# A change to a kernel

A Trainium2 kernel in raw Bass. Each change is traced through the code before it is run; then its result is given, and at the end why.

## The inputs

From the reference program:

~~~python
D_MODEL = 1024
BATCH = 1
SEQ = 1024
DEPTH = 2
DEC_BATCH = 8
DEC_SEQ = 1
PAST_LEN = 2048
PAGE_SIZE = 128
N_A = DEPTH // 2
N_B = DEPTH - N_A
GLA_HEADS = 4
GLA_DK = D_MODEL // 2 // GLA_HEADS
GLA_DV = (3 * D_MODEL // 4) // GLA_HEADS
GLA_QK = GLA_HEADS * GLA_DK
GLA_V = GLA_HEADS * GLA_DV
GLA_RANK = 16
GLA_TAU = 16.0
GLA_CHUNK = 64
HEAD_DIM = 64
DIL_KV_HEADS = 4
DIL_PAIRS = ((128, 1), (512, 4), (2048, 16))
N_GROUPS = len(DIL_PAIRS)
WIN_MAX = max(w for w, _ in DIL_PAIRS)
B_Q = N_GROUPS * DIL_KV_HEADS * HEAD_DIM
B_KV = DIL_KV_HEADS * HEAD_DIM
MEM_TOKENS = 256
MEM_HEADS = 4
MEM_Q = MEM_HEADS * HEAD_DIM
A_SPLITS = [GLA_QK, 2 * GLA_QK, 2 * GLA_QK + GLA_V, 2 * GLA_QK + 2 * GLA_V,
            2 * GLA_QK + 2 * GLA_V + GLA_RANK]
A_IN = 2 * GLA_QK + 2 * GLA_V + GLA_RANK + MEM_Q
A_OUT = GLA_V + MEM_Q
B_IN = B_Q + MEM_Q
B_OUT = B_KV + MEM_Q
D_FF = -(-8 * D_MODEL // (3 * 256)) * 256
ROPE_THETA = 10000.0
EPS = 1e-6
def setup_inputs(seed: int = 0) -> dict:
    key = jax.random.key(seed)
    ks = iter(jax.random.split(key, 32))
    def nrm(shape, scale):
        return jax.random.normal(next(ks), shape, jnp.float32) * scale
    def gain(shape):
        return 1.0 + nrm(shape, 0.05)
    win_rows = min(WIN_MAX, PAST_LEN)
    return {
        "x_prompt": nrm((BATCH, SEQ, D_MODEL), 1.0),
        "x_sample": nrm((DEC_BATCH, DEC_SEQ, D_MODEL), 1.0),
        "state_gla": nrm((N_A, DEC_BATCH, GLA_HEADS, GLA_DK, GLA_DV), 0.5),
        "cache_win_k": nrm((DEC_BATCH, win_rows, DIL_KV_HEADS, HEAD_DIM), 1.0),
        "cache_win_v": nrm((DEC_BATCH, win_rows, DIL_KV_HEADS, HEAD_DIM), 1.0),
        "cache_mem_k": nrm((DEPTH, DEC_BATCH, MEM_TOKENS, MEM_HEADS, HEAD_DIM), 1.0),
        "cache_mem_v": nrm((DEPTH, DEC_BATCH, MEM_TOKENS, MEM_HEADS, HEAD_DIM), 1.0),
        "mem_prompt": nrm((BATCH, MEM_TOKENS, D_MODEL), 1.0),
        "norm1": gain((DEPTH, D_MODEL)),
        "norm2": gain((DEPTH, D_MODEL)),
        "a_w_in": nrm((N_A, D_MODEL, A_IN), D_MODEL ** -0.5),
        "a_w_gate2": nrm((N_A, GLA_RANK, GLA_QK), GLA_RANK ** -0.5),
        "a_b_gate": nrm((N_A, GLA_QK), 0.1),
        "a_g_onorm": gain((N_A, GLA_DV)),
        "a_w_out": nrm((N_A, A_OUT, D_MODEL), A_OUT ** -0.5),
        "kv_norm": gain((D_MODEL,)),
        "w_kv": nrm((D_MODEL, 2 * B_KV), D_MODEL ** -0.5),
        "g_k": gain((HEAD_DIM,)),
        "b_w_in": nrm((N_B, D_MODEL, B_IN), D_MODEL ** -0.5),
        "b_g_q": gain((N_B, HEAD_DIM)),
        "b_w_out": nrm((N_B, B_OUT, D_MODEL), B_OUT ** -0.5),
        "mem_norm": gain((DEPTH, D_MODEL)),
        "w_mem_kv": nrm((DEPTH, D_MODEL, 2 * MEM_Q), D_MODEL ** -0.5),
        "g_mem_q": gain((DEPTH, HEAD_DIM)),
        "g_mem_k": gain((DEPTH, HEAD_DIM)),
        "w_ffn_gu": nrm((DEPTH, D_MODEL, 2 * D_FF), D_MODEL ** -0.5),
        "w_ffn_down": nrm((DEPTH, D_FF, D_MODEL), D_FF ** -0.5),
    }
def setup_inputs(seed=0):
    import zlib
    import numpy as np
    out = dict(_drawn_inputs(seed))
    spreads = {}
    factors = {'b_g_q': 8.0, 'g_mem_q': 8.0}
    for name, (base, spread) in spreads.items():
        noise = np.random.default_rng([zlib.crc32(name.encode()), seed]).standard_normal(out[name].shape)
        drawn = base * np.exp(spread * noise) if base else spread * noise
        out[name] = __import__('jax').numpy.asarray(drawn.astype(out[name].dtype))
    for name, factor in factors.items():
        out[name] = (out[name] * factor).astype(out[name].dtype)
    return out
~~~

## The kernel

This version passes the check below. Parts that the changes do not touch are left out, as marked.

~~~python
from contextlib import ExitStack
import numpy as np
import concourse.bass as bass
from concourse import mybir
F32 = mybir.dt.float32
F32R = mybir.dt.float32r
BF16 = mybir.dt.bfloat16
U8 = mybir.dt.uint8
ACT = mybir.ActivationFunctionType
ALU = mybir.AluOpType
AX = mybir.AxisListType
P = 128
D = 1024
KT = D // P
SEQ, NB = 1024, 8
T = SEQ + NB
CH = T // 3
NCH = 3
MEM = 256
HD = 64
H = 4
# ... lines 22 to 46 left out
def chunk(c):
    return slice(c * CH, (c + 1) * CH)
# ... lines 49 to 80 left out
    before = {0: blk - 1 if blk >= 1 else None, 1: blk - 4 if blk >= 4 else None, 2: None}[g]
# ... lines 82 to 88 left out
def trunk_program(nc, x_d, mem_d, w_d, cst_d, lvl_d, tri_d, gain_d, gate2_d, rope_d, state_d,
# ... lines 90 to 92 left out
    with ctx:
        def at(name, shape, offset, dt=F32):
# ... lines 95 to 104 left out
        O_X = O_W + 36864
# ... lines 106 to 121 left out
        O_L = O_C + 18144
# ... lines 123 to 131 left out
        o_a = at("o_a", [P, 6, T], O_L)
        O_V = O_L + 8 * ROW
# ... lines 134 to 146 left out
        v3 = at("v3", [P, 3, NBLK, 6 * HD], O_X + 16384)
# ... lines 148 to 179 left out
        g_rows = [at("g_rows", [P, 2, T], O_X + 20480), at("g_rows3", [P, 2, T], O_V)]
# ... lines 181 to 237 left out
        s_gland, s_gsmp, s_osq, s_osum, s_oln, s_ors, s_onm, s_y, s_chi, s_clo = (sem(n) for n in (
# ... lines 239 to 307 left out
        halves_of = (slice(0, HD), slice(HD, P))
        def norm_half(n, half):
            return 2 * n + half
# ... lines 311 to 317 left out
        def _(sp):
# ... lines 319 to 330 left out
            def gates_in(hh):
                half = slice(HD * (hh % 2), HD * (hh % 2) + HD)
                rows = g_rows[hh // 3]
                sp.dma_start(rows[:, 0], g_spill[:, hh]).then_inc(s_gland, 16)
                sp.dma_start(rows[half, 1], g_spill[half, 4 + hh // 2]).then_inc(s_gland, 16)
# ... lines 336 to 343 left out
            sp.wait_ge(s_y, 1)
            gates_in(1)
            sp.wait_ge(s_sn, 8)
            sp.dma_start(sstate_d[0], st_ring[:, 0]).then_inc(s_sout, 16)
            sp.wait_ge(s_so, 1)
            sp.wait_ge(s_sout, 16)
            sp.dma_start(st_ring[:, 0], state_d[2]).then_inc(s_sin, 16)
            sp.wait_ge(s_y, 2)
            gates_in(2)
            sp.wait_ge(s_sn, 16)
            sp.dma_start(sstate_d[1], st_ring[:, 1]).then_inc(s_sout, 16)
            sp.wait_ge(s_so, 2)
            sp.wait_ge(s_sout, 32)
            sp.wait_ge(s_sin, 48)
            sp.dma_start(st_ring[:, 1], state_d[3]).then_inc(s_sin, 16)
            for hh in range(2, H):
                sp.wait_ge(s_sn, 8 * (hh + 1))
                sp.dma_start(sstate_d[hh], st_ring[:, hh % 2]).then_inc(s_sout, 16)
            sp.wait_ge(s_go, H)
            gates_in(3)
            for u in range(U_AOUT + 3, U_AOUT + 5):
                load_unit(u)
            load_groups((U_AOUT + 5) // WSLOT, NUNIT // WSLOT)
            for u in range(NUNIT // WSLOT * WSLOT, NUNIT):
                sp.wait_ge(s_wlo, u + 1 - WSLOT)
                sp.dma_start(w_raw[:, u % WSLOT], w_d[u]).then_inc(s_w[u % WSLOT], 16)
        @block.gpsimd
        def _(pool):
            def split(s, landed, made, used):
                pool.wait_ge(s_w[s], landed)
                if used is not None:
                    pool.wait_ge(s_wused, used)
                nc.gpsimd.tensor_tensor(w_hi[:, s], w_raw[:, s], zero[:].broadcast_to([P, 1024]), ALU.add).then_inc(s_whi, 1)
                pool.wait_ge(s_whi, made)
                nc.gpsimd.tensor_tensor(w_lo[:, s], w_raw[:, s], w_hi[:, s].bitcast(F32), ALU.subtract).then_inc(s_wlo, 1)
            pool.wait_ge(s_gain, 16)
            nc.gpsimd.memset(zero[:], 0.0).then_inc(s_zero, 1)
            pool.wait_ge(s_zero, 1)
            for s in range(WSLOT):
                split(s, 16, s + 1, None)
            def split_unit(u):
                split(u % WSLOT, 16 * (u // WSLOT + 1), u + 1, u + 1 - WSLOT)
            G_GLA = (U_AOUT - 1) // WSLOT
            with pool.Fori(1, G_GLA) as g:
                for s in range(WSLOT):
                    split(s, 16 * g + 16, WSLOT * g + (s + 1), WSLOT * g + (s + 1 - WSLOT))
            split_unit(U_AOUT - 1)
            pool.wait_ge(s_wused, U_AIN + NA_IN)
            nc.gpsimd.tensor_copy(sel8[:].rearrange("p (j r) -> p j r", j=4), ident[0:NB, :].rearrange("p (r j) -> p j r", j=4)).then_inc(s_prep, 1)
            nc.gpsimd.memset(k_wide[:], 0.0).then_inc(s_prep, 1)
            def widened(wide, rows):
                for m in range(2):
                    v = wide[:]
                    nc.gpsimd.tensor_copy(bass.AP(v.tensor, v.offset + P * m + m, [[2 * P * H, P], [2 * P, H], [32, 4]]),
                                          rows[:, :, SEQ + 4 * m:SEQ + 4 * m + 4]).then_inc(s_prep, 1)
            for hh in range(H):
                b_cum = b_cums[hh % 2]
                for l in range(NSTEP):
                    n = NSTEP * hh + l
                    if l == NLEV:
                        continue
                    if l == 0:
                        pool.wait_ge(s_bc, NBLK * (hh + 1))
                    if hh == 0 and l == 2:
                        pool.wait_ge(s_prep, SP_KEYS_CLEAR)
                        widened(k_wide, k_a)
                    if hh == 1 and l == 0:
                        pool.wait_ge(s_dpok, 1)
                        nc.gpsimd.memset(q_one[:], 0.0).then_inc(s_prep, 1)
                    if hh == 1 and l == 1:
                        pool.wait_ge(s_prep, SP_QUERIES_CLEAR)
                        widened(q_one, q_a)
                    if n >= 3:
                        pool.wait_ge(s_mu, n - 2)
                    if l < NLEV:
                        s = 2 ** l
                        lo_, hi_ = halves(b_cum[:], s)
                        dlo, dhi = halves(dec[:, n % 3], s)
                        ref = lo_[:, :, s - 1:s].broadcast_to(list(lo_.shape))
                        nc.gpsimd.tensor_tensor(dlo, ref, lo_, ALU.subtract)
                        nc.gpsimd.tensor_tensor(dhi, hi_, ref, ALU.subtract).then_inc(s_df, 1)
                    else:
# ... lines 426 to 431 stand in the diff
            pool.wait_ge(s_sx, SX_OUTS)
            for u in range(U_AOUT, U_AOUT + 2):
                split_unit(u)
            with pool.Fori((U_AOUT + 2) // WSLOT, U_KV // WSLOT) as g:
                for s in range(WSLOT):
                    split(s, 16 * g + 16, WSLOT * g + (s + 1), WSLOT * g + (s + 1 - WSLOT))
            for t in range(NB_IN):
                u = U_KV + t
                g0 = G_KV if t in B_K or t in B_V else G_N1 + KT
                pool.wait_ge(s_w[u % WSLOT], 16 * (u // WSLOT + 1))
                rows = w_raw[:, u % WSLOT].rearrange("p (k m) -> p k m", k=KT)
                nc.gpsimd.tensor_tensor(rows, rows, gain[:, g0:g0 + KT].unsqueeze(2).broadcast_to([P, KT, P]), ALU.mult).then_inc(s_wg, 1)
                pool.wait_ge(s_wg, t + 1)
                split(u % WSLOT, 16 * (u // WSLOT + 1), u + 1, u + 1 - WSLOT)
            pool.wait_ge(s_wused, U_KV + NB_IN)
            pool.wait_ge(s_rok, ROPE_K)
            for t in range(2):
                nc.gpsimd.tensor_copy(kp[:, 0, t].rearrange("p (n r m) -> p n r m", n=2, r=4),
                                      k_b[:, t, 0:SEQ].rearrange("p (n m r) -> p n r m", n=2, r=4)).then_inc(s_kp, 1)
            for t in range(2):
                nc.gpsimd.tensor_copy(kp[:, 1, t].rearrange("p (c m) -> p c m", c=8),
                                      k_b[:, t, 0:SEQ].rearrange("p (m c) -> p c m", c=8)).then_inc(s_kp, 1)
            nc.gpsimd.memset(pw_blk[:], 0.0).then_inc(s_wpz, 1)
            nc.gpsimd.memset(v3[:].rearrange("p g n (t x e) -> p (g n t) x e", t=2, e=HD)[:, :, 1], 1.0).then_inc(s_ones3, 1)
            with pool.Fori((U_KV + NB_IN) // WSLOT, NUNIT // WSLOT) as g:
                for s in range(WSLOT):
                    split(s, 16 * g + 16, WSLOT * g + (s + 1), WSLOT * g + (s + 1 - WSLOT))
            for u in range(NUNIT // WSLOT * WSLOT, NUNIT):
                split(u % WSLOT, 16 * (u // WSLOT + 1), u + 1, u + 1 - WSLOT)
        @block.tensor
        def _(pe):
            def product(out, parts, middle=None):
                n = len(parts)
                for i, (wh, wl, xh, xl) in enumerate(parts):
                    if middle and i == n // 2:
                        pe.wait_ge(*middle)
                    pe.matmul(out, wh, xh, start=(i == 0), stop=False)
                    pe.matmul(out, wh, xl, start=False, stop=False)
                    mm = pe.matmul(out, wl, xh, start=False, stop=(i == n - 1))
                return mm
            def tile_parts(s, cols, nk=KT, base=0, row=0):
                def w(t, k):
                    return t[:, s, base + k * P:base + (k + 1) * P]
                return [(w(w_hi, k), w(w_lo, k), x_hi[:, row + k, cols], x_lo[:, row + k, cols]) for k in range(nk)]
            def norm_sum(n, nk, width):
                pe.wait_ge(s_fold, n + 1)
                if n >= 2:
                    pe.wait_ge(s_ln, n - 1)
                for k in range(nk):
                    src = sq[:, k, 0:width] if nk > 1 else sq[:, (n - 1) % NCH, 0:width]
                    mm = pe.matmul(banks[6 + n % 2][:, 0:width], ones, src, start=(k == 0), stop=(k == nk - 1))
                mm.then_inc(s_sum, 1)
            def head_sum(i, width):
                pe.wait_ge(s_hsq, i + 1)
                if i >= 1:
                    pe.wait_ge(s_hln, i)
                pe.matmul(banks[6][:, 0:width], head_ones, hsq[:, i % 2, 0:width], start=True, stop=True).then_inc(s_hsum, 1)
            def mem_tile(t):
                pe.wait_ge(s_wlo, U_MEM + t + 1)
                if t == 0:
                    pe.wait_ge(s_ml0, 1)
                if t == 4:
                    pe.wait_ge(s_lo, 1)
                if t >= 6:
                    pe.wait_ge(s_ev, t - 5)
                li, c0 = t // 4, T - 2 * MEM
                mm = product(banks[t % 6][:, 0:MEM], tile_parts((U_MEM + t) % WSLOT, slice(c0 + li * MEM, c0 + (li + 1) * MEM)))
                mm.then_inc(s_wused, 1)
            pe.wait_ge(s_cst, 16)
            norm_sum(0, 2, MEM)
            for t in range(8):
                mem_tile(t)
                if t == 2:
                    norm_sum(NORM_A1, 2, CH)
                if t == 5:
                    norm_sum(NORM_A1 + 1, 2, CH)
            def mem_attention(L, mq, n):
                if n in MEM_AT[L]:
                    i = MEM_AT[L].index(n)
                    a = NBLK * L + i
# ... lines 512 to 528 left out
                if n - 4 in MEM_AT[L]:
# ... lines 530 to 534 left out
                    for r in range(2):
                        for kt in range(2):
                            for par in range(2):
                                j, head = 2 * par + r, 2 * r + par
                                mm = pe.matmul(banks[5][halves_of[par], r * P:(r + 1) * P], mv_t[:, L, kt, head * HD:(head + 1) * HD],
# ... lines 540 to 624 left out
            def level_scores(hh, l):
# ... lines 626 to 632 left out
                for b in range(NBLK):
                    cols = slice(b * P, (b + 1) * P)
                    out = pair[b // 4][:, (b % 4) * P:(b % 4 + 1) * P]
                    if l < NLEV:
                        mm = pe.matmul(out, dqk[:, n % 2, cols], dqk[:, n % 2, cols], start=True, stop=True)
                    elif l == NLEV:
                        mm = pe.matmul(out, k_a[:, hh, cols], q_a[:, hh, cols], start=True, stop=True)
                    else:
                        mm = pe.transpose(out, dqk[:, n % 2, cols], ident)
# ... lines 642 to 654 left out
            def outs(hh):
                half = slice(HD * (hh % 2), HD * (hh % 2) + HD)
                pe.wait_ge(s_cp, NBLK * (hh + 1))
                pe.wait_ge(s_st, NBLK * (hh + 1))
                for b in range(NBLK):
                    cols = slice((b % 4) * P, (b % 4 + 1) * P)
                    for e0, e1, out in ((0, P, banks[4 + b // 4][:, cols]), (P, DV, banks[6 + b // 4][half, cols])):
# ... lines 662 to 665 left out
            def out_sums(hh, b):
                half = slice(HD * (hh % 2), HD * (hh % 2) + HD)
                cols = slice(512 * b, 512 * b + 512)
# ... lines 669 to 677 left out
                pe.matmul(bk[:], ones, o_sq[:, 0, cols], start=True, stop=False)
                pe.matmul(bk[:], ones[half], o_sq[half, 1, cols], start=False, stop=True).then_inc(s_osum, 1)
# ... lines 680 to 691 left out
            def sample_updates(r):
# ... lines 693 to 697 left out
                for m in range(2):
                    for j in range(4):
                        rows = slice(32 * j, 32 * j + 32)
# ... lines 701 to 744 left out
            for hh in range(H):
                half = slice(HD * (hh % 2), HD * (hh % 2) + HD)
                c0 = (hh // 2) * P
                pe.transpose(banks[0][:, hh * P:(hh + 1) * P], v_one[:, hh * DV:hh * DV + P], ident)
                mm = pe.matmul(banks[1][half, c0:c0 + P], v_one[:, hh * DV + P:(hh + 1) * DV], ident, start=True, stop=True)
# ... lines 750 to 773 left out
            def swiglu(L, norm, u0, ev0, next_norm):
# ... lines 775 to 777 left out
                def step(j, first=False, last=False):
                    order = [(q, c) for q in range(4) for c in range(NCH)]
                    if first:
                        order = [(q, c) for c in range(NCH) for q in range(2)] + order[6:]
                    for q, c in order:
                        s = (u0 + q) % WSLOT
                        if c == 0 or first:
                            pe.wait_ge(s_wlo, u0 + q + 1 if first else 6 * j + (u0 + q + 1))
                        middle = None
                        if first and q < 2:
                            pe.wait_ge(s_lo, norm_half(norm + c, 0))
                            middle = s_lo, norm_half(norm + c, 1)
                        if q >= 2:
                            sem_, at_ = ((s_sil, s_hid)[q % 2], 6 * JFF * L + c + 1)
                            pe.wait_ge(sem_, at_ if first else 6 * j + at_)
                        elif not first:
# ... lines 794 to 797 left out
                    pe.wait_ge(s_wlo, u0 + 6 if first else 6 * j + (u0 + 6))
                    for c in range(NCH):
                        at_ = 6 * JFF * L + 3 + c + 1
                        pe.wait_ge(s_hlo, at_ if first else 6 * j + at_)
                        for m in range(KT):
                            n = KT * c + m
                            if n < 6:
                                sem_, at_ = (s_sil if n < 3 else s_hid, 6 * JFF * L + 3 + n % 3 + 1)
                                pe.wait_ge(sem_, at_ if first else 6 * j + at_)
                            else:
                                at_ = 24 * JFF * L + n - 5
                                pe.wait_ge(s_down, at_ if first else 24 * j + at_)
                            cols = slice(m * P, (m + 1) * P)
                            mm = product(banks[n % 6][:, 0:CH], [(w_hi[:, sd[f], cols], w_lo[:, sd[f], cols], hid_hi[:, f, chunk(c)],
# ... lines 812 to 818 left out
                step(0, first=True)
# ... lines 820 to 974 left out
            def value_products(pair, w):
# ... lines 976 to 983 left out
                for x in range(2):
                    for m, blk in enumerate(qs):
                        e0 = 3 * HD * pair + HD * x
                        lhs = v3[:, g, blk - back, e0:e0 + P]
                        rhs = pw[:, i % 2, x, m]
                        if g == 2:
                            for b in range(2):
                                mm = pe.matmul(banks[4 + 2 * x + b][:, blk::8], lhs, rhs[:, HD * b:HD * b + HD], start=(w == 0 and m == 0),
# ... lines 992 to 1011 left out
        def _(act):
# ... lines 1013 to 1031 left out
            def norm_hi(n, dst):
                for half in range(2):
                    act.wait_ge(s_xt, norm_half(n, half))
                    k = slice(HK * half, HK * (half + 1))
# ... lines 1036 to 1040 left out
            def head_rstd(i, width):
# ... lines 1042 to 1044 left out
                rstd_of(banks[6][:, 0:width], rstd[:, i % 2, 0:width], 1.0 / HD, s_hln, s_hrs, i)
# ... lines 1046 to 1071 left out
            def mem_attention(L, n):
                if n in MEM_AT[L]:
# ... lines 1074 to 1077 left out
                    for par in range(2):
                        for r in range(2):
                            j = 2 * par + r
                            op = nc.scalar.activation(mem_pr[L][:, j], banks[3 + par][:, r * MEM:(r + 1) * MEM], ACT.Exp,
                                                      scale=HD ** -0.5, bias=nbias[:, j:j + 1], accum_out=psums[:, j:j + 1])
# ... lines 1083 to 1091 left out
            def mem_samples(L, part):
                bk, dp, dst4, p_blk = mem_bk, dps[L], dst4s[L], p_blks[L]
                if part == 0:
                    act.wait_ge(s_dnb, 2 * L + 2)
                    nc.scalar.activation(dp[:], bk, ACT.Exp, scale=HD ** -0.5, bias=dst4[:, 1:2], accum_out=dst4[:, 2:3]).then_inc(s_dpe, 1)
# ... lines 1097 to 1184 left out
            def outs_kept(hh):
                half = slice(HD * (hh % 2), HD * (hh % 2) + HD)
# ... lines 1187 to 1190 left out
                for b in range(2):
                    cols = slice(512 * b, 512 * b + 512)
                    nc.scalar.activation(o_sq[:, 0, cols], banks[4 + b][:], ACT.Square)
                    nc.scalar.activation(o_sq[half, 1, cols], banks[6 + b][half], ACT.Square).then_inc(s_osq, 1)
                    nc.scalar.activation(o_a[:, hh, cols], banks[4 + b][:], ACT.Copy, scale=gain[:, G_ON:G_ON + 1]).then_inc(s_oe, 1)
                    nc.scalar.activation(o_a[half, 4 + hh // 2, cols], banks[6 + b][half], ACT.Copy, scale=gain[half, G_ON + 1:G_ON + 2]).then_inc(s_oe, 1)
            def out_logs(hh, b):
                act.wait_ge(s_osum, 2 * hh + b + 1)
                if hh >= 1 and b == 0:
                    act.wait_ge(s_y, hh)
# ... lines 1201 to 1263 left out
            def mix_hi(rows, cols, src):
                nc.scalar.activation(x_hi[:, rows, cols], src, ACT.Copy).then_inc(s_chi, 1)
            every = slice(0, T)
            act.wait_ge(s_ss, NSTEP * H)
            act.wait_ge(s_y, H - 1)
            mix_hi(slice(6, 8), every, mq_a[:])
            act.wait_ge(s_sy, 1)
            mix_hi(slice(0, 3), every, o_a[:, 0:3])
            mix_hi(slice(4, 5), every, o_a[:, 4:5])
# ... lines 1273 to 1282 left out
            for c in range(NCH):
                act.wait_ge(s_y, H - 1 + (1 if c == 0 else 2))
                nc.scalar.activation(x_hi[:, 3:6:2, chunk(c)], o_a[:, 3:6:2, chunk(c)], ACT.Copy).then_inc(s_chi, 1)
# ... lines 1286 to 1303 left out
            def swiglu(L, norm, u0, mm0):
                norm_after_residual(norm)
                def step(j, first=False):
                    def at_(base, k):
                        return base if first else k * j + base
                    for f in range(2):
                        for c in range(NCH):
                            if c < NCH - 1:
                                act.wait_ge(s_mm, at_(mm0 + (2 * c + 1 if first and f == 0 else 4 * f + c + 1), MM_FF))
# ... lines 1313 to 1315 left out
                            if done > 0 or not first:
# ... lines 1317 to 1321 left out
                step(0, first=True)
# ... lines 1323 to 1380 left out
            nc.scalar.activation(pd[:], banks[6][:, 0:3 * NWIN].rearrange("p (g m) -> p g m", g=3), ACT.Exp, scale=HD ** -0.5,
# ... lines 1382 to 1386 left out
            for i in range(12):
                g, b = i // 4, i % 4
                act.wait_ge(s_v3t, i + 1)
                nc.scalar.activation(v3[:, g, 2 * b:2 * b + 2].rearrange("p n (t x e) -> p (n t) x e", t=2, e=HD)[:, :, 0::2],
                                     banks[4 + i % 2][:].rearrange("p (n x e) -> p n x e", n=4, e=HD), ACT.Copy).then_inc(s_v3, 1)
# ... lines 1392 to 1399 left out
            for i in range(2 * NW):
# ... lines 1401 to 1405 left out
                for x in range(2):
                    nc.scalar.activation(pw[:, i % 2, x, 0:n], banks[2 * (i % 2) + x][:, 0:n * P].rearrange("p (n m) -> p n m", n=n), ACT.Exp,
                                         scale=HD ** -0.5).then_inc(s_we, 1)
# ... lines 1409 to 1427 left out
        def _(dve):
# ... lines 1429 to 1434 left out
            def norm_apply(n, src, g0, rs, dst, done=s_xt):
                w = src.shape[2]
                dve.wait_ge(s_rs, n + 1)
                for k in range(KT):
                    op = nc.vector.scalar_tensor_tensor(out=dst[:, k], in0=src[:, k], scalar=gain[:, g0 + k:g0 + k + 1],
                                                        in1=rs[:, n % 2, 0:w], op0=ALU.mult, op1=ALU.mult)
# ... lines 1441 to 1443 left out
            def norm_lo(n, dst, hi, src):
                for half in range(2 if n else 1):
                    k = slice(HK * half, HK * (half + 1)) if n else slice(0, KT)
                    dve.wait_ge(s_hi, norm_half(n, half) if n else 1)
# ... lines 1448 to 1454 left out
            def head_apply(i, src, g, dst):
                dve.wait_ge(s_hrs, i + 1)
                nc.vector.scalar_tensor_tensor(out=dst, in0=src, scalar=gain[:, g:g + 1], in1=rstd[:, i % 2, 0:src.shape[1]],
                                               op0=ALU.mult, op1=ALU.mult).then_inc(s_hn, 1)
# ... lines 1459 to 1463 left out
            first, second = slice(T - 2 * MEM, T - MEM), slice(T - MEM, T)
            dve.wait_ge(s_mh0, 1)
            nc.vector.tensor_tensor(x_lo[:, :, first], mem_xt[:, 0], x_hi[:, :, first].bitcast(F32), ALU.subtract).then_inc(s_ml0, 1)
# ... lines 1467 to 1476 left out
            def mem_attention(L, mq, n):
                if n in MEM_AT[L]:
# ... lines 1479 to 1487 left out
                    nc.vector.tensor_scalar(nbias, nmax, HD ** -0.5, None, ALU.mult).then_inc(s_nb, 1)
                if n - 1 in MEM_AT[L]:
# ... lines 1490 to 1495 left out
                    for j in range(H):
                        op = nc.vector.tensor_scalar(mem_pr[L][:, j], mem_pr[L][:, j], rsums[:, j:j + 1], None, ALU.mult)
# ... lines 1498 to 1502 left out
            def cumulate(hh):
# ... lines 1504 to 1509 left out
                for b in range(NBLK):
                    cols = slice(b * P, (b + 1) * P)
                    nc.vector.tensor_tensor_scan(b_cums[hh % 2][:, cols], ones, z[:, cols], 0.0, ALU.mult, ALU.add).then_inc(s_bc, 1)
# ... lines 1513 to 1533 left out
            def mem_samples(L, mq, part):
                bk, q_blk, p_blk, dp, dst4 = mem_bk, q_blks[L], p_blks[L], dps[L], dst4s[L]
                if part == 0:
# ... lines 1537 to 1539 left out
                    for t in range(2):
                        for par in range(2):
                            blk = q_blk[halves_of[par], t]
                            diag = bass.AP(blk.tensor, blk.offset + 2 * t + par, [[2 * NB * 32, HD], [36, NB]])
                            nc.vector.tensor_copy(diag, mq[halves_of[par], t, SEQ:T]).then_inc(s_qb, 1)
                if part == 1:
# ... lines 1546 to 1548 left out
                    nc.vector.tensor_scalar(dst4[:, 1:2], dst4[:, 0:1], HD ** -0.5, None, ALU.mult).then_inc(s_dnb, 1)
                if part == 2:
                    dve.wait_ge(s_dpe, L + 1)
                    nc.vector.reciprocal(dst4[:, 3:4], dst4[:, 2:3]).then_inc(s_dra, 1)
                    dve.wait_ge(s_dra, L + 1)
                    nc.vector.tensor_scalar(dp[:], dp[:], dst4[:, 3:4], None, ALU.mult).then_inc(s_dpn, 1)
                if part == 3:
                    dve.wait_ge(s_dpo, 2 * L + 1)
                    nc.vector.tensor_tensor(dp[:], bk, smp_head.rearrange("p t m -> p (t m)"), ALU.mult).then_inc(s_dpn, 1)
                if part == 4:
                    dve.wait_ge(s_dpo, 2 * L + 2)
                    nc.vector.tensor_copy(mq[:, :, SEQ:T], bk[:, 0:2 * NB].rearrange("p (t b) -> p t b", t=2)).then_inc(s_dpok, 1)
            dve.wait_ge(s_lvl_in, 16)
            nc.vector.tensor_copy(lvl[:], lvl_raw[:]).then_inc(s_lvl, 1)
            dve.wait_ge(s_wused, U_AIN + NA_IN)
            for hh in range(2):
                nc.vector.memset(s_accs[hh][:], 0.0).then_inc(s_sz, 1)
            def decayed(hh, l):
                n = NSTEP * hh + l
                dve.wait_ge(s_ex, n + 1)
                if l == NLEV:
                    dve.wait_ge(*((s_go, hh) if hh >= 1 else (s_dpo, 1)))
                    nc.vector.tensor_tensor(q_dec[:], q_a[:, hh, 0:SEQ], dec[:, n % 3], ALU.mult).then_inc(s_mu, 1)
                    return
                if n >= 2:
                    dve.wait_ge(s_ss, n - 1)
                if l == NLEV + 1:
                    nc.vector.tensor_tensor(dqk[:, n % 2], k_a[:, hh, 0:SEQ], dec[:, n % 3], ALU.mult).then_inc(s_mu, 1)
                    return
                s = 2 ** l
                elo, ehi = halves(dec[:, n % 3], s)
                xlo, xhi = halves(dqk[:, n % 2], s)
                nc.vector.tensor_tensor(xlo, halves(k_a[:, hh, 0:SEQ], s)[0], elo, ALU.mult)
                nc.vector.tensor_tensor(xhi, halves(q_a[:, hh, 0:SEQ], s)[1], ehi, ALU.mult).then_inc(s_mu, 1)
            def keep(hh, l):
                n = NSTEP * hh + l
                dve.wait_ge(s_ss, n + 1)
                if l == 0 and hh >= 2:
                    dve.wait_ge(s_go, hh - 1)
                if l == 0:
                    dve.wait_ge(s_sz, 2)
                    dve.wait_ge(s_lvl, 1)
                if NBLK * hh + l >= 1:
                    dve.wait_ge(s_cp, NBLK * hh + l)
                if l < NLEV:
                    s = 2 ** l
                    for b in range(2):
                        into = s_accs[hh % 2][:, 4 * b:4 * b + 4].rearrange("p b (n h s) -> p b n h s", h=2, s=s)[:, :, :, 1]
                        mask = halves(lvl[:, l], s)[1].unsqueeze(1).broadcast_to(list(into.shape))
                        scores = banks[2 * (n % 2) + b][:].rearrange("p (b n h s) -> p b n h s", b=4, h=2, s=s)[:, :, :, 1]
                        op = nc.vector.copy_predicated(into, mask, scores)
                    op.then_inc(s_cp, 1)
                    return
                for b in range(2):
                    op = nc.vector.copy_predicated(s_accs[hh % 2][:, 4 * b:4 * b + 4], lvl[:, l:l + 1].broadcast_to([P, 4, P]),
                                                   banks[2 * (n % 2) + b][:].rearrange("p (j m) -> p j m", j=4))
                op.then_inc(s_cp, 1)
            def states(hh):
                for b in range(NBLK):
                    dve.wait_ge(s_kv, NBLK * hh + 2 * (b // 2) + 2)
                    up = banks[4 + b // 2][:, (b % 2) * DV:(b % 2 + 1) * DV]
                    if b == 0:
                        if hh >= 1:
                            dve.wait_ge(s_gst, 16 * hh)
                            dve.wait_ge(s_go, hh)
                        nc.vector.tensor_copy(st[:, 0], up).then_inc(s_st, 1)
                        dve.wait_ge(s_be, hh + 1)
                    else:
                        dve.wait_ge(s_st, NBLK * hh + b)
                        nc.vector.scalar_tensor_tensor(out=st[:, b], in0=st[:, b - 1], scalar=b_end[:, b:b + 1], in1=up,
                                                       op0=ALU.mult, op1=ALU.add).then_inc(s_st, 1)
            def sample_states(r, part):
                dve.wait_ge(s_su, r + 1)
                if part == 0:
                    dve.wait_ge(s_sin, 16 * max(r + 1, 2))
                    dve.wait_ge(s_as, r + 1)
                for b in range(4 * part, 4 * part + 4):
                    nc.vector.scalar_tensor_tensor(out=st_ring[:, r % 2, b], in0=st_ring[:, r % 2, b], scalar=a_smp[:, r, b:b + 1],
                                                   in1=banks[4 + b % 4][:, (b // 4) * DV:(b // 4 + 1) * DV],
                                                   op0=ALU.mult, op1=ALU.add).then_inc(s_sn, 1)
            def out_gated(hh, cols):
# ... lines 1630 to 1640 stand in the diff
                op.then_inc(s_y, 1)
            mem_samples(0, mq_a, 0)
            for hh in range(H):
                for l in range(NSTEP):
                    decayed(hh, l)
                    if l == 6 and hh + 1 < H:
                        cumulate(hh + 1)
                    if hh == 0 and l in (3, 4, 7, 8):
                        mem_samples(0, mq_a, {3: 1, 4: 2, 7: 3, 8: 4}[l])
                    h0, l0 = divmod(NSTEP * hh + l - 2, NSTEP)
                    if h0 >= 0 and l0 <= NLEV:
                        keep(h0, l0)
                    if l == 1 and hh >= 1:
                        states(hh - 1)
                    if 1 <= hh < H - 1:
                        if l == 7:
                            out_gated(hh - 1, slice(0, SEQ))
                            sample_states(hh - 1, 0)
                        if l == 8:
                            sample_states(hh - 1, 1)
                    if hh == H - 1:
                        if l in (5, 7):
                            sample_states(l // 2, 0)
                            sample_states(l // 2, 1)
                        if l == 6:
                            out_gated(hh - 1, slice(0, SEQ))
            keep(H - 1, NLEV)
            states(H - 1)
            dve.wait_ge(s_sx, SX_OUTS)
            dve.wait_ge(s_gsmp, 16)
            for rows, bk, g0 in ((slice(0, 4), banks[0], G_ON), (slice(4, 6), banks[1], G_ON + 1)):
                n = rows.stop - rows.start
                for j in range(4):
                    op = nc.vector.scalar_tensor_tensor(out=o_a[:, rows, SEQ + j:T:4], in0=bk[:, 0:n * P].rearrange("p (n m) -> p n m", n=n)[:, :, 32 * j:32 * j + 2],
                                                        scalar=gain[:, g0:g0 + 1], in1=g_smp[:, rows, j::4], op0=ALU.mult, op1=ALU.mult)
            op.then_inc(s_sy, 1)
            def mix_lo(rows, cols, src):
                nc.vector.tensor_tensor(x_lo[:, rows, cols], src, x_hi[:, rows, cols].bitcast(F32), ALU.subtract).then_inc(s_clo, 1)
            every = slice(0, T)
            dve.wait_ge(s_chi, 2)
            mix_lo(slice(0, 3), every, o_a[:, 0:3])
            dve.wait_ge(s_chi, 3)
            dve.wait_ge(s_go, H)
            mix_lo(slice(4, 5), every, o_a[:, 4:5])
            dve.wait_ge(s_gst, 16 * H)
            mix_lo(slice(6, 8), every, mq_a[:])
            for c in range(NCH):
                if c < 2:
                    out_gated(H - 1, slice(512 * c, 512 * c + 512))
                dve.wait_ge(s_chi, NCH + c + 1)
                mix_lo(slice(3, 6, 2), chunk(c), o_a[:, 3:6:2, chunk(c)])
            def add_residual(order, mm0, u0, per_unit, n0):
                L = n0 // 24
                mm = a = 0
                for n in range(len(order) + 2):
                    if n < len(order):
                        t, c = order[n]
                        if c < NCH - 1 or t % per_unit < per_unit - 1:
                            mm += 1
                            dve.wait_ge(s_mm, mm0 + mm)
                        else:
                            dve.wait_ge(s_wused, u0 + t // per_unit + 1)
                        nc.vector.tensor_tensor(h[:, t, chunk(c)], h[:, t, chunk(c)], banks[n % 6][:, 0:CH], ALU.add).then_inc(s_res, 1)
                    m = n - 2
                    if m >= 0 and order[m][0] > 0:
                        acc = sq[:, order[m][1]]
                        dve.wait_ge(s_tsq, n0 + m + 1)
                        if a >= 1:
                            dve.wait_ge(s_tacc, 18 * L + min(a, 18))
                        nc.vector.tensor_tensor(acc, acc, sq[:, 3 + m % 5], ALU.add).then_inc(s_tacc if a < 18 else s_fold, 1)
                        a += 1
            dve.wait_ge(s_h, 32)
            add_residual(STEPS_AO, MM_AOUT, U_AOUT, 1, 0)
            def swiglu(L, norm, g0, u0, mm0, last_norm):
                for c in range(NCH):
                    apply_chunk(norm + c, c, g0, rstd)
                    lo_chunk(norm + c, c)
                def step(j, first=False, last=False):
                    def at_(base, k):
                        return base if first else k * j + base
                    for f in range(2):
                        for c in range(NCH + 1):
                            if c < NCH:
                                i = 6 * JFF * L + 3 * f + c
                                dve.wait_ge(s_sil, at_(i + 1, 6))
                                if c < NCH - 1:
                                    dve.wait_ge(s_mm, at_(mm0 + (2 * c + 2 if first and f == 0 else 4 * f + 2 + c + 1), MM_FF))
                                else:
                                    dve.wait_ge(s_wused, at_(u0 + 2 * f + 2, 6))
                                if i >= 3 or not first:
                                    dve.wait_ge(s_hlo, at_(i - 2, 6))
                                nc.vector.tensor_tensor(hid[:, c], sil[:, c], banks[3 + c][:, 0:CH], ALU.mult).then_inc(s_hid, 1)
# ... lines 1733 to 1737 left out
                    for c in range(NCH):
                        for m in range(KT):
# ... lines 1740 to 1745 left out
                            if not first:
# ... lines 1747 to 1750 left out
                step(0, first=True)
# ... lines 1752 to 1754 left out
            def wide_apply(n, c):
                dve.wait_ge(s_lo, norm_half(n - 1, 1))
                dve.wait_ge(s_rs, n + 1)
                for half in range(2):
                    k = slice(HK * half, HK * (half + 1))
                    nc.vector.tensor_tensor(xt[:, k], h[:, k, chunk(c)], rstd_b[:, n % 2:n % 2 + 1].broadcast_to([P, HK, CH]), ALU.mult).then_inc(s_xt, 1)
# ... lines 1761 to 1773 left out
            for n in range(3 * NB_IN):
# ... lines 1775 to 1781 left out
                if n - 2 in ROPE_B:
# ... lines 1783 to 1786 left out
                    nc.vector.tensor_tensor(x, x, rope[:, 0, chunk(c)], ALU.mult).then_inc(s_rc, 1)
                    nc.vector.tensor_tensor(turned, turned, rope[:, 1, chunk(c)], ALU.mult).then_inc(s_rs_, 1)
# ... lines 1789 to 1802 left out
                if n == NB_NORM + 3:
# ... lines 1804 to 1806 left out
                    for g in range(3):
                        for t2 in range(2):
                            for par in range(2):
                                v = qw_blk[halves_of[par], g, t2]
                                diag = bass.AP(v.tensor, v.offset + 2 * t2 + par, [[3 * 2 * NB * 32, HD], [36, NB]])
# ... lines 1812 to 1826 left out
            def window_samples(part):
                if part == 0:
# ... lines 1829 to 1831 left out
                    nc.vector.tensor_scalar(wst[:, 1:2], wst[:, 0:1], HD ** -0.5, None, ALU.mult).then_inc(s_db, 1)
                if part == 1:
# ... lines 1834 to 1836 left out
                    nc.vector.tensor_scalar(pd[:], pd[:], wst[:, 3:4], None, ALU.mult).then_inc(s_dp, 1)
# ... lines 1838 to 1840 left out
                    nc.vector.tensor_scalar(wst[:, 8:16], smp_col, wst[:, 4:5], None, ALU.mult).then_inc(s_dn, 1)
                if part == 2:
                    dve.wait_ge(s_dnb_, 1)
                    nc.vector.tensor_tensor(v_new[:], banks[6][:, 384:384 + 2 * NB].rearrange("p (t b) -> p t b", t=2), v_b[:, :, SEQ:T],
                                            ALU.mult).then_inc(s_dvn, 1)
                if part == 3:
                    dve.wait_ge(s_do, 1)
                    nc.vector.tensor_tensor(w_own[:], banks[6][:, 0:256], smp_head.rearrange("p t m -> p (t m)"), ALU.mult).then_inc(s_dp, 1)
# ... lines 1849 to 1878 left out
            nc.vector.tensor_scalar(nm_row[:], m_row[:], -1.0, None, ALU.mult).then_inc(s_nm, 1)
# ... lines 1880 to 1884 left out
            def scaled(pair, b):
                cols = slice(512 * b, 512 * b + 512)
# ... lines 1887 to 1891 left out
                if not direct:
                    for x in range(2):
                        nc.vector.tensor_copy(o_sb[halves_of[x], cols], banks[4 + 2 * x + b][halves_of[x]]).then_inc(s_woc, 1)
                dve.wait_ge(s_wl, 2 * n + 2)
                nc.vector.reciprocal(o_rl[:, cols], o_rl[:, cols]).then_inc(s_wor, 1)
                dve.wait_ge(s_wor, n + 1)
                if direct:
                    for x in range(2):
                        op = nc.vector.tensor_tensor(tok_b[halves_of[x], pair, cols], banks[4 + 2 * x + b][halves_of[x]], o_rl[halves_of[x], cols], ALU.mult)
                    op.then_inc(s_wod, 1)
                else:
                    dve.wait_ge(s_woc, 2 * n + 2)
                    nc.vector.tensor_tensor(tok_b[:, pair, cols], o_sb[:, cols], o_rl[:, cols], ALU.mult).then_inc(s_wod, 1)
# ... lines 1905 to 1917 left out
def _constants():
    i = np.arange(P)
    half = i // 64
    ident = np.eye(P)
    head = (half[:, None] == half[None, :]) * 1.0
# ... lines 1923 to 1925 left out
    smp_head = (i[:, None, None] % H == 2 * np.arange(2)[None, :, None] + half[None, None, :]).reshape(P, 2 * P) * 1.0
# ... lines 1927 to 1929 left out
        same = (i[:, None] // (2 * s)) == (i[None, :] // (2 * s))
# ... lines 1931 to 1939 left out
    half_n = HD // 2
# ... lines 1941 to 1957 left out
def kernel(x_prompt, x_sample, state_gla, cache_win_k, cache_win_v, cache_mem_k, cache_mem_v, mem_prompt,
# ... lines 1959 to 1983 left out
    two = lambda v: np.tile(v, 2)[:, None]
# ... lines 1985 to 2002 left out
    rows_of = lambda name: r[name].transpose(2, 1, 0).reshape(T, H, HD)
    kw, vw = rows_of("out_kwin"), rows_of("out_vwin")
    mem_out = lambda name: r[name].transpose(1, 3, 2, 0).reshape(2, 1, MEM, H, HD)
    return (y[:SEQ].reshape(1, SEQ, D), y[SEQ:].reshape(NB, 1, D),
            r["out_gstate"].reshape(1, 1, H, P, DV), r["out_sstate"].transpose(2, 0, 1, 3).reshape(1, NB, H, P, DV),
            kw[:SEQ].reshape(1, SEQ, H, HD), vw[:SEQ].reshape(1, SEQ, H, HD),
            kw[SEQ:].reshape(NB, 1, H, HD), vw[SEQ:].reshape(NB, 1, H, HD),
            mem_out("out_mk"), mem_out("out_mv"))
~~~

## The check

Each version is built for the chip and then run in the instruction-level simulator with its race detector on. The run must end, and the outputs must be finite and agree with the reference within bounds. A version can fail by a data race, a semaphore race, a deadlock, NaN or inf, wrong values, a read of memory that it has not written, or a refusal by the build. The simulator fills memory that was never written with NaN and refuses most reads of bytes that still belong to an earlier tile.

## Change 1, to the kernel above

~~~diff
--- before.py
+++ after.py
@@ -426,6 +426,17 @@
                         v = b_cum[:].rearrange("p (n s) -> p n s", s=P)
                         nc.gpsimd.tensor_tensor(dec[:, n % 3].rearrange("p (n s) -> p n s", s=P), v[:, :, P - 1:P].broadcast_to([P, NBLK, P]), v,
                                                 ALU.subtract).then_inc(s_df, 1)
+                if hh >= 1:
+                    half = slice(HD * ((hh - 1) % 2), HD * ((hh - 1) % 2) + HD)
+                    prompt = slice(0, SEQ)
+                    pool.wait_ge(s_gland, 32 * hh)
+                    pool.wait_ge(s_onm, 3 * hh - 1)
+                    x = o_a[:, hh - 1, prompt]
+                    nc.gpsimd.tensor_tensor(x, x, g_rows[0][:, 0, prompt], ALU.mult).then_inc(s_onm, 1)
+                    pool.wait_ge(s_onm, 3 * hh)
+                    x = o_a[half, 4 + (hh - 1) // 2, prompt]
+                    nc.gpsimd.tensor_tensor(x, x, g_rows[0][half, 1, prompt], ALU.mult).then_inc(s_y, 1)
+                    pool.wait_ge(s_y, hh)
             pool.wait_ge(s_sn, 8 * H)
             pool.wait_ge(s_sout, 16 * H)
             pool.wait_ge(s_so, H)
@@ -1630,11 +1641,14 @@
                 half = slice(HD * (hh % 2), HD * (hh % 2) + HD)
                 rs, rows = o_rss[hh // 3], g_rows[hh // 3]
                 dve.wait_ge(s_ors, 2 * hh + (1 if cols.stop == 512 else 2))
-                dve.wait_ge(s_gland, 32 * (hh + 1))
+                if hh == H - 1:
+                    dve.wait_ge(s_gland, 32 * (hh + 1))
                 pieces = ((o_a[:, hh, cols], rs[:, cols], rows[:, 0, cols]), (o_a[half, 4 + hh // 2, cols], rs[half, cols], rows[half, 1, cols]))
                 for x, r, g in pieces:
                     nc.vector.tensor_tensor(x, x, r, ALU.mult).then_inc(s_onm, 1)
-                first = 2 * hh if hh < H - 1 else 2 * hh + 2 * (cols.start // 512)
+                if hh < H - 1:
+                    return
+                first = 3 * hh + 2 * (cols.start // 512)
                 for i, (x, r, g) in enumerate(pieces):
                     dve.wait_ge(s_onm, first + i + 1)
                     op = nc.vector.tensor_tensor(x, x, g, ALU.mult)
~~~

### Trace

1. The diff, hunk by hunk.
   - Pool, end of each `hh >= 1` pass: waits on `s_gland` and `s_onm`, multiplies `o_a[:, hh - 1, 0:SEQ]` by `g_rows[0][:, 0]` (increments `s_onm`), waits on `s_onm`, multiplies the half row `4 + (hh - 1) // 2` by `g_rows[0][half, 1]` (increments `s_y`), waits on `s_y`.
   - DVE `out_gated`: the `s_gland` wait stays only for `hh == 3`.
   - DVE `out_gated`: for `hh < 3` the gate multiplies go and the function returns; for `hh == 3`, `first` becomes `3 * hh + 2 * (cols.start // 512)`.

2. Legality. The Pool operands are `o_a` and `g_rows[0]`, both made by `at` with an SBUF-style offset. `rows` was a DVE operand there before, and the DMA that fills it proves SBUF, since DMA cannot reach PSUM. Inputs and output of each multiply start in the same half. No PSUM bank is touched by Pool.

3. The counts of `s_onm`. Head 0: DVE makes 1 and 2, Pool waits 2 (`3*1 - 1`), makes 3 and waits 3. Head 1: DVE makes 4, 5; Pool waits 5, makes 6. Head 2: DVE makes 7, 8; Pool waits 8, makes 9. Head 3, `cols` 0 to 512: DVE makes 10, 11 and waits `first + 1 = 10`, then 11. Second half: 12, 13, with `first = 11` and waits 12, 13. The numbers agree.

4. Can DVE's increments for head 1 meet Pool's wait for head 0? DVE waits `s_ors` at 4 for head 1, and ACT's `out_logs(1, 0)` first does `act.wait_ge(s_y, hh)`, that is `s_y >= 1`, Pool's last act for head 0. Head 2 is held by `s_y >= 2` in the same way. For head 3 ACT's first `mix_hi` follows `act.wait_ge(s_y, H - 1)`, and DVE waits `s_chi >= 2` before `out_gated(3, ...)`. That keeps `s_onm` and `s_y` in one order, although two engines now increment them.

5. Is Pool's pair safe across the Q7 cores? The two multiplies touch different rows, and Pool waits `s_onm` at `3 * hh` before the second. The increment of `s_y` therefore implies that both are complete. The Trainium skill's GPSIMD page warns that consecutive Pool instructions are no barrier between cores; here the wait on the first one's completion supplies it. `gates_in(1)` and `gates_in(2)`, which rewrite `g_rows[0]`, follow `s_y` at 1 and 2, so no gate row is overwritten while read.

6. Does blocking Pool make a cycle? At the end of head 1 Pool has issued its differences through n = 17. It then needs `s_onm >= 2` from DVE at (1, l = 7), whose `decayed` step needs only n = 16. At the end of head 2 it needs DVE at (2, 7), with n = 26 already issued. At the end of head 3 it needs DVE at (3, 6), with n up to 35 issued. `s_gland` 32, 64 and 96 come from `gates_in(0)` (left out), `gates_in(1)` after `s_y` 1 and `gates_in(2)` after `s_y` 2. SP's waits before `gates_in(2)` (`s_sn` 8, `s_so` 1, `s_sout` 16) name work of head 0. The printed lines show no cycle; the places of `out_logs` on ACT are left out.

7. Readers of the finished `o_a`. DVE's `mix_lo(slice(0, 3), ...)` follows `s_chi >= 2`, which follows ACT's `s_y >= 3`. Row 4 is read after `s_chi >= 3`. Rows 3 and 5 go through `s_y >= 4` or 5. The sample writes go to columns from SEQ upward, while Pool writes 0 to SEQ. No byte overlaps.

8. The removed wait. What else did `dve.wait_ge(s_gland, 32 * (hh + 1))` hold? In the earlier code DVE passed `s_gland >= 96` at (3, l = 6), inside `out_gated(2)`. Later in DVE's program come `sample_states(3, ...)` at l = 7, which brings `s_sn` to 32, and `keep(3, NLEV)`, which brings `s_cp` to `NBLK * 4`. SP issues `gates_in(3)` after `s_sn >= 32` and `sp.wait_ge(s_go, H)`. PE's `outs(3)` waits for `s_cp` at `NBLK * 4`. So that wait came before the two DMAs of `gates_in(3)`.

9. Now DVE does not wait for 96. Pool does, at the end of its head 3, after its last `s_df`. Is Pool's passage of `s_gland >= 96` required before `gates_in(3)`?
   - `s_sn >= 32` comes from DVE's `sample_states(3)`. It follows `out_gated(2)`, which waits only `s_ors` and increments `s_onm`; no gate is needed.
   - `s_go >= 4` follows PE's `outs(3)`, with `s_cp` and `s_st` from DVE. These need Pool's differences, all issued before Pool's gate wait.
   - The lines that would need `s_y >= 3` are ACT's `out_logs(3, 0)`, which uses sums taken after `outs(3)`, and the mix. Both are later.
   - SP itself waits neither for `s_y` 3 nor for `s_gland` 96 before `gates_in(3)`.
   
   No printed line orders it. Lines 662 to 665 are left out; the verdict rests on the printed ones.

10. Could SP's other waits imply that `gates_in(2)` has landed? After it SP waits `s_sn`, `s_so`, `s_sout` and `s_sin`, which count other DMAs and compute; `s_sout` at 32 counts the `sstate_d[1]` store, which SP issues after `gates_in(2)` on the same queue, and whether that shows `gates_in(2)` landed is left open. The Trainium skill's DMA page states that completion is not FIFO per issuing engine, and that two DMAs in flight on one semaphore can fill a count before the earlier one has landed. `gates_in(2)` lifts `s_gland` from 64 towards 96 with two DMAs, and `gates_in(3)` adds 32 more to the same semaphore. If both were in flight, partial increments of the second pair could satisfy Pool's wait at 96 while a row of `gates_in(2)` is still landing. Even on a schedule where 96 arrives first, the increments of `gates_in(3)` are unordered with Pool's wait.

11. Earlier heads do not share this. `gates_in(1)` needs `s_y` 1 and `gates_in(2)` needs `s_y` 2, each after Pool's own `s_gland` wait. Only head 3 leaves on `s_go` instead of `s_y`, since it uses another buffer at `O_V`. A stale read of `g_rows[0]` would be a consequence of the early wait.

12. Weighing. Counts, buffer reuse and readers close, and no deadlock appears. The unordered `gates_in(3)` increments against Pool's `s_gland >= 96` stand on every schedule as a missing order, while stale gates would need both pairs in flight. The forecast is a semaphore race on `s_gland`.

Verdict before the run: it fails with a semaphore race (chance of passing: 17 in 100).

### Result

The version passed the check. It also gave the right result on a Trainium2 chip.

## Why change 1 passed

A near version failed with a data race:

~~~text
RaceCondition: Serialization hazard (Pool instruction with Q7 core 0 reading SBUF partitions 64-79 then Pool instruction with Q7 core 4 reading SBUF partitions 64-79): the earlier instruction is Pool instruction #124 and engine Pool is only synchronized with Pool instructions through #123 when the current instruction issues; two Q7 cores both reading, or both writing, the same 16 SBUF partitions at the same time can corrupt data and hang the Pool engine (seen on trn2 hardware). Make the Pool engine wait for the earlier instruction's completion before it issues the current one.
Earlier instruction:
[cut]
~~~

From that version to this one:

~~~diff
--- before.py
+++ after.py
@@ -437,4 +437,5 @@
                     x = o_a[half, 4 + (hh - 1) // 2, prompt]
                     nc.gpsimd.tensor_tensor(x, x, g_rows[0][half, 1, prompt], ALU.mult).then_inc(s_y, 1)
+                    pool.wait_ge(s_y, hh)
             pool.wait_ge(s_sn, 8 * H)
             pool.wait_ge(s_sout, 16 * H)
~~~

The easiest place to break is the seam after Pool's second multiply at `hh == 2`. There `half` is `slice(64, 128)`, so the operands start at partition 64. Q7 cores are counted from the start partition, so core 0 reads 64-79. The next Pool instruction is the `hh == 3`, `l == 0` subtract on `b_cum`, starting at partition 0, where core 4 reads 64-79.

Its own waits, `s_bc` at `NBLK * 4` and `s_mu` at 25 (n = 27), count DVE work from (2, 6) or earlier. Neither shows that the multiply has finished. `pool.wait_ge(s_y, hh)`, with `hh` = 2, does, since that multiply makes `s_y` 2.

The near version lacks only this line. Its message names core 0 then core 4 on 64-79, with Pool synchronized through #123 but not #124. No other Pool instruction printed starts at partition 64, so #124 is that multiply. The #123 bound fits `pool.wait_ge(s_onm, 3 * hh)`, which also guards the seam before, from start 0 to start 64.

The rule comes from the message: two cores both reading, or both writing, the same 16 partitions need a completion wait between them. The counts hold too: `s_onm` runs 3, 6, 9, then DVE waits 10, 11, 12 and 13.

The trace in hindsight. Step 5 missed the real risk. It asked whether the two multiplies share rows, cited the warning about cores, and stopped at `s_onm`. It did not count the cores from each start partition and never asked what `pool.wait_ge(s_y, hh)` does for the next Pool instruction. `half`, with 64 as its start at `hh == 2`, followed by a subtract over all partitions, showed the need.

Step 10's last sentence and step 12 turned the missing printed order of step 9 into a race "on every schedule". Step 9 does show that neither `sp.wait_ge(s_sn, 8 * (hh + 1))` nor `sp.wait_ge(s_go, H)` requires Pool's `s_gland` wait at 96 by any printed chain. But the run reported no semaphore race, so the forecast of step 12 was false. What orders it, or why the detector accepts it, is not settled by the printed lines. Stale gates from a mixed count were not seen in either passing run; other timings are not run.

To carry over. When work moved to Pool uses operands starting at partition 64 beside ones starting at 0, recount the Q7 cores from each start partition. Check for a wait on the earlier instruction's completion at both seams.
